# A change to a kernel

A Trainium2 kernel in Tile. Each change is traced through the code before it is run; then its result is given, and at the end why.

## The inputs

From the reference program:

~~~python
D_MODEL = 1024
BATCH = 1
SEQ = 1024
DEPTH = 2
N_META = 16
HEAD_DIM = 64
A_Q_HEADS = D_MODEL // HEAD_DIM
A_KV_HEADS = A_Q_HEADS // 4
IDX_HEADS = 8
IDX_DIM = 64
B_HEADS = D_MODEL // HEAD_DIM
D_FF = 4 * D_MODEL
BLOCK = 128
TOPK_MAX = 256
ROPE_THETA = 10000.0
EPS = 1e-6
N_A = DEPTH // 2
N_B = DEPTH - N_A
A_Q_W = A_Q_HEADS * HEAD_DIM
A_KV_W = A_KV_HEADS * HEAD_DIM
IDX_Q_W = IDX_HEADS * IDX_DIM
A_SPLITS = (A_Q_W, A_Q_W + A_KV_W, A_Q_W + 2 * A_KV_W,
            A_Q_W + 2 * A_KV_W + IDX_Q_W, A_Q_W + 2 * A_KV_W + IDX_Q_W + IDX_DIM)
A_IN_W = A_SPLITS[-1] + IDX_HEADS
B_W = B_HEADS * HEAD_DIM
KV_IN_W = 2 * B_W + B_HEADS
kernel_name = "yoco_dsa_fox_hybrid"
_drawn_inputs = setup_inputs
def setup_inputs(seed: int = 0) -> dict:
    key = jax.random.key(seed)
    ks = jax.random.split(key, 18)
    def dense(k, shape, fan_in, scale=1.0):
        return jax.random.normal(k, shape, jnp.float32) * (scale * fan_in ** -0.5)
    def gain(k, shape):
        return 1.0 + 0.02 * jax.random.normal(k, shape, jnp.float32)
    kv_kv = dense(ks[11], (D_MODEL, 2 * B_W), D_MODEL)
    kv_f = dense(ks[17], (D_MODEL, B_HEADS), D_MODEL, 0.25)
    return {
        "x": jax.random.normal(ks[0], (BATCH, SEQ, D_MODEL), jnp.float32),
        "meta_tokens": jax.random.normal(ks[1], (N_META, D_MODEL), jnp.float32),
        "attn_norm": gain(ks[2], (DEPTH, D_MODEL)),
        "mlp_norm": gain(ks[3], (DEPTH, D_MODEL)),
        "mlp_w1": dense(ks[4], (DEPTH, D_MODEL, D_FF), D_MODEL),
        "mlp_w2": dense(ks[5], (DEPTH, D_FF, D_MODEL), D_FF),
        "a_w_in": dense(ks[6], (N_A, D_MODEL, A_IN_W), D_MODEL),
        "a_q_gain": gain(ks[7], (N_A, HEAD_DIM)),
        "a_k_gain": gain(ks[8], (N_A, HEAD_DIM)),
        "a_w_out": dense(ks[9], (N_A, A_Q_W, D_MODEL), A_Q_W),
        "kv_norm": gain(ks[10], (D_MODEL,)),
        "kv_w": jnp.concatenate([kv_kv, kv_f], axis=1),
        "kv_f_bias": jax.random.uniform(ks[12], (B_HEADS,), jnp.float32, 1.0, 4.0),
        "kv_k_gain": gain(ks[13], (HEAD_DIM,)),
        "b_w_q": dense(ks[14], (N_B, D_MODEL, B_W), D_MODEL),
        "b_q_gain": gain(ks[15], (N_B, HEAD_DIM)),
        "b_w_out": dense(ks[16], (N_B, B_W, D_MODEL), B_W),
    }
def setup_inputs(seed=0):
    import zlib
    import numpy as np
    out = dict(_drawn_inputs(seed))
    spreads = {}
    factors = {'attn_norm': 3.578,
     'a_q_gain': 8.0,
     'a_k_gain': 8.0,
     'kv_norm': 8.0,
     'kv_k_gain': 8.0,
     'b_q_gain': 8.0}
    for name, (base, spread) in spreads.items():
        noise = np.random.default_rng([zlib.crc32(name.encode()), seed]).standard_normal(out[name].shape)
        drawn = base * np.exp(spread * noise) if base else spread * noise
        out[name] = __import__('jax').numpy.asarray(drawn.astype(out[name].dtype))
    for name, factor in factors.items():
        out[name] = (out[name] * factor).astype(out[name].dtype)
    return out
~~~

## The kernel

This version passes the check below. Parts that the changes do not touch are left out, as marked.

~~~python
import math
from contextlib import ExitStack
from itertools import islice
import concourse.bass as bass
import concourse.tile as tile
from concourse import mybir
from concourse.masks import make_identity
from concourse._compat import with_exitstack
F32 = mybir.dt.float32
F32R = mybir.dt.float32r
I32 = mybir.dt.int32
AF = mybir.ActivationFunctionType
OP = mybir.AluOpType
PSUM = bass.MemoryType.PSUM
P = 128
D = 1024
NK = D // P
SEQ = 1024
NMETA = 16
T = SEQ + NMETA
NB = SEQ // P
NW = NB + 1
HD = 64
AH = 16
# ... lines 25 to 28 left out
EPS = 1e-6
# ... lines 30 to 33 left out
CH_A = ((0, 348), (348, 346), (694, 346))
CH_Q = ((NMETA, 342), (NMETA + 342, 342), (NMETA + 684, 340))
CH_B = ((NMETA, 512), (NMETA + 512, 512))
CH_V = ((0, NMETA + 256), (NMETA + 256, 256), (NMETA + 512, 256), (NMETA + 768, 256))
SQW = 348
HMAX = T // 2
# ... lines 40 to 42 left out
ROPE_POOL = tuple(f"q{i}" for i in range(8)) + ("k0", "k1")
# ... lines 44 to 47 left out
L = [NMETA + P * (b + 1) for b in range(NB)]
# ... lines 49 to 55 left out
WIN = [(0, NMETA)] + [(NMETA + P * b, P) for b in range(NB)]
VWIN = [(P * b, P) for b in range(NB)] + [(SEQ, NMETA)]
# ... lines 58 to 83 left out
def trunk(ctx: ExitStack, tc: tile.TileContext, x, meta_tokens, attn_norm, mlp_norm, mlp_w1, mlp_w2,
          a_w_in, a_q_gain, a_k_gain, a_w_out, kv_norm, kv_w, kv_f_bias, kv_k_gain,
# ... lines 86 to 89 left out
    cst = ctx.enter_context(tc.tile_pool(name="cst", bufs=1))
    psum = {}
    def open_banks(name, sizes=None):
        psum.pop("wide", None)
        psum["n"] = sizes or {"ps": 4, "pt": 3, "po": 1, "pw": 2}
        psum["p"] = tc.alloc_tile_pool(name=name, bufs=1, space=PSUM, reuse_waits="tile")
    open_banks("psa", {"ps": 2, "pw": 3})
    wp = ctx.enter_context(tc.tile_pool(name="wp", bufs=2))
    big = ctx.enter_context(tc.tile_pool(name="big", bufs=1))
    n_ps = [0]
    def wide():
        n_ps[0] += 1
        return psum["p"].tile([P, 1024], F32, tag="pw", name=f"ps{n_ps[0]}", bufs=psum["n"].get("pw", 2))
    def bank(tag="ps"):
        if tag == "ps" and "wide" in psum:
            if not psum["wide"]:
                t = wide()
                psum["wide"] += [t[:, 512:], t[:, 0:512]]
            return psum["wide"].pop()
        n_ps[0] += 1
        tag = tag if tag in psum["n"] else "ps"
        return psum["p"].tile([P, 512], F32, tag=tag, name=f"ps{n_ps[0]}", bufs=psum["n"][tag])
    nc.scalar.preload_act_table_set("natural_log_exp_and_others")
    ident = cst.tile([P, P], F32, name="ident")
    make_identity(nc, ident)
# ... lines 115 to 123 left out
    nc.vector.memset(ones, -0.5 / D)
    eps = cst.tile([P, 1], F32, name="eps")
    nc.vector.memset(eps, EPS)
    gains = cst.tile([P, 6], F32, name="gains")
    G_AQ, G_AK, G_BK, G_BQ = (gains[:, i:i + 1] for i in range(4))
    ng = cst.tile([P, 4, NK], F32, name="ng")
    def copy(dst, src, scale=1.0):
        nc.scalar.activation(dst, src, AF.Copy, scale=scale)
    def f32(ap):
        return ap.bitcast(F32)
    def split(hi, lo, src, pool=False):
        copy(hi, src)
        (nc.gpsimd if pool else nc.vector).tensor_tensor(lo, src, f32(hi), OP.subtract)
    n_w = [0]
    def w_tiles():
        n_w[0] += 1
        i = n_w[0]
        return (wp.tile([P, NK, P], F32, tag="wr", name=f"wr{i}"), wp.tile([P, NK, P], F32R, tag="wh", name=f"wh{i}"),
                wp.tile([P, NK, P], F32R, tag="wl", name=f"wl{i}"))
    def weights(w, c0, n, r0=0, gain=None, pool=False):
        raw, wh, wl = w_tiles()
        nc.sync.dma_start(raw[:, :, 0:n], w[r0:r0 + D, c0:c0 + n].rearrange("(k p) m -> p k m", p=P))
        if gain is not None:
            nc.gpsimd.tensor_tensor(raw[:, :, 0:n], raw[:, :, 0:n],
                                    gain.rearrange("p (k o) -> p k o", o=1).to_broadcast([P, NK, n]), OP.mult)
        split(wh[:, :, 0:n], wl[:, :, 0:n], raw[:, :, 0:n], pool)
        return wh, wl
    def wide_weights(w, c0, gain=None):
        out_ = []
        for half in range(2):
            raw, wh, wl = (t.rearrange("p k m -> p (k m)").rearrange("p (k m) -> p k m", k=NK // 2) for t in w_tiles())
            nc.sync.dma_start(raw, w[half * 512:half * 512 + 512, c0:c0 + 256].rearrange("(k p) m -> p k m", p=P))
            if gain is not None:
                g = gain[:, 4 * half:4 * half + 4]
                nc.gpsimd.tensor_tensor(raw, raw, g.rearrange("p (k o) -> p k o", o=1).to_broadcast([P, NK // 2, 256]),
                                        OP.mult)
# ... lines 160 to 168 stand in the diff
                    nc.tensor.matmul(o[0:n, 0:m], a[:, k, 0:n], b[:, k, s:s + m],
                                     start=(k == 0 and j == 0), stop=(k == NK - 1 and j == 2))
            if k == NK - 1:
                evac([(o, s, m) for o, (s, m) in zip(outs, chunks)])
            yield
    def gemm_c(w, c0, n, xh, xl, chunks, evac, gain=None, pool=False, fine=False):
        wh, wl = weights(w, c0, n, 0, gain, pool)
        post = None
        for s, m in chunks:
            o = bank()
            for k in range(NK):
                for j, (a, b) in enumerate(((wh, xh), (wh, xl), (wl, xh))):
                    nc.tensor.matmul(o[0:n, 0:m], a[:, k, 0:n], b[:, k, s:s + m],
                                     start=(k == 0 and j == 0), stop=(k == NK - 1 and j == 2))
                if fine and k in (2, 5):
                    if post is not None:
                        post()
                        post = None
                    yield
            if post is not None:
                post()
            post = evac(o, s, m)
            yield
        if post is not None:
            post()
    def gemm_v(w, c0, xh, xl, evac, gain=None):
        ws = wide_weights(w, c0, gain)
        for t, (t0, n) in enumerate(VWIN):
            o = bank()
            for half, (wh, wl) in enumerate(ws):
                for k in range(NK // 2):
                    for j, (a, b) in enumerate(((xh, wh), (xl, wh), (xh, wl))):
                        nc.tensor.matmul(o[0:n, 0:256], a[:, 4 * half + k, t0:t0 + n], b[:, k, :],
                                         start=(half == 0 and k == 0 and j == 0),
                                         stop=(half == 1 and k == NK // 2 - 1 and j == 2))
            evac(t, n, o)
            yield
    def weave(*gs):
        live = [[g[0], g[1], 0, g[2] if len(g) > 2 else 1.0] for g in gs]
# ... lines 208 to 212 left out
    def run(g):
        for _ in g:
            pass
    def pump(g, n):
        for _ in range(n):
            if next(g, "end") == "end":
                return False
        return True
    def chain(*gs):
        for g in gs:
            yield from g
    def newton(y, v, y2):
        nc.vector.scalar_tensor_tensor(y2, v, -0.5 * EPS, y2, OP.add, OP.mult)
        nc.vector.scalar_tensor_tensor(y, y2, 1.5, y, OP.add, OP.mult)
    def rsqrt_small(v, y, y2):
        nc.scalar.activation(y2, v, AF.Ln)
        nc.scalar.activation(y, y2, AF.Exp, scale=-0.5)
        nc.vector.tensor_tensor(y2, y, y, OP.mult)
        nc.vector.tensor_tensor(y2, y2, v, OP.mult)
        nc.vector.tensor_scalar(y2, y2, -0.5, 1.5, OP.mult, OP.add)
# ... lines 233 to 264 stand in the diff
    s3 = big.tile([P, IH, T], F32R, tag="A", name="qis")
    scb = big.tile(FULL, F32, tag="B", name="sc")
    sc = scb.rearrange("p k t -> p (k t)")
    spare = sc[:, SC_W:]
    eqb, rank = spare[:, 0:T], spare[:, T:2 * T]
    wi = spare[0:IH, T:2 * T]
    ajunk = spare[:, 2 * T:2 * T + L[6] // 2].bitcast(mybir.dt.bfloat16)
    sqa = spare[:, 2 * T + L[6] // 2:3 * T + L[6] // 2]
    bias0 = sqa
    def scs(b):
        return sc[:, SC_OFF[b]:SC_OFF[b] + L[b]]
    att_in = tc.alloc_tile_pool(name="att_in", bufs=1, reuse_waits="tile")
    tri = att_in.tile([P, P], F32, name="tri")
    nc.vector.memset(tri, 0.0)
    nc.gpsimd.affine_select(out=tri, in_=tri, pattern=[[-1, P]], compare_op=OP.is_ge, fill=NEG,
                            base=0, channel_multiplier=1)
    xst = att_in.tile([P, NW, AG, P], F32, tag="va", name="xst")
    ka = att_in.tile([P, AG // 2, T], F32, name="ka")
    s8 = att_in.tile([P, 3, NW * AH], F32, name="s8")
    xp = tc.alloc_tile_pool(name="xp", bufs=1, reuse_waits="tile")
    xh = xp.tile(FULL, F32R, name="xh")
    xl = xp.tile(FULL, F32R, name="xl")
# ... lines 287 to 289 left out
    gB, xsq = ka[:, 0, 0:D], ka[:, 1, 0:D]
    x_st = att_in.tile([P, NW, 4], F32, name="x_st")
    def prenorm():
        for t, (t0, n) in enumerate(WIN):
            xt = vaf[:, t % 4 * D:t % 4 * D + D]
            nc.sync.dma_start(xt[0:n], x_rows(t))
            if t == 0:
                nc.sync.dma_start(gB, attn_norm[0:1, :].to_broadcast([P, D]))
            ss, v, y, y2 = (x_st[0:n, t, i:i + 1] for i in range(4))
            nc.scalar.activation(xsq[0:n], xt[0:n], AF.Square, accum_out=ss)
            nc.scalar.activation(v, ss, AF.Ln, bias=eps[0:n], scale=1.0 / D)
            nc.scalar.activation(y, v, AF.Exp, scale=-0.5)
            nc.vector.tensor_scalar(v, ss, -0.5 / D, None, OP.mult)
# ... lines 303 to 305 left out
            pt = wide().rearrange("p (k q) -> p k q", k=NK)
            for k in range(NK):
                nc.tensor.transpose(pt[:, k, 0:n], xt[0:n, k * P:(k + 1) * P], ident[0:n, 0:n])
            split(xh[:, :, t0:t0 + n], xl[:, :, t0:t0 + n], pt[:, :, 0:n])
            yield
    w_in = a_w_in[0]
    with tc.tile_pool(name="inw", bufs=2, reuse_waits="tile") as iw:
        rc = iw.tile([P, T], F32, name="rc", bufs=1)
        rs = iw.tile([P, T], F32, name="rs", bufs=1)
        def rope(src, dst, rows, name, s, m):
            rot = iw.tile([P, HWID], F32, tag="rot", name=f"rot{name}_{s}", bufs=3)[0:rows, 0:m]
            src, c, sn = src[0:rows, 0:m], rc[0:rows, s:s + m], rs[0:rows, s:s + m]
            for q in range(0, rows, 32):
                o = q ^ 32
                nc.sync.dma_start(rot[q:q + 32], src[o:o + 32])
            nc.gpsimd.tensor_tensor(rot, rot, sn, OP.mult)
            nc.gpsimd.tensor_tensor(src, src, c, OP.mult)
            (nc.gpsimd if name in ROPE_POOL else nc.vector).tensor_tensor(dst, src, rot, OP.add)
        trifar = iw.tile([P, P], F32, name="trifar", bufs=1)
# ... lines 325 to 327 left out
        kih = iw.tile([P, T], F32R, name="kih", bufs=1)
        kil = iw.tile([P, T], F32R, name="kil", bufs=1)
        wsg = iw.tile([P, NB, IH], F32, name="wsg", bufs=1)
        wab = iw.tile([P, NB, IH], F32, name="wab", bufs=1)
        def raw_tile(name, s):
            return iw.tile([P, HWID], F32, tag="raw", name=f"raw_{name}_{s}", bufs=5)
        def ends(s):
            return s == CH_A[-1][0]
        def ki_evac(o, s, m):
            raw = raw_tile("ki", s)
            cs = slice(s, s + m)
            copy(raw[0:HD, 0:m], o[0:HD, 0:m])
            copy(wi[:, cs], o[HD:HD + IH, 0:m])
            rope(raw, raw[0:HD, 0:m], HD, "ki", s, m)
            split(kih[0:HD, cs], kil[0:HD, cs], raw[0:HD, 0:m])
# ... lines 343 to 346 left out
            def post():
                wt = bank("pt")
                for b in bs:
                    t0 = NMETA + P * b
                    nc.tensor.transpose(wt[:, b * IH:b * IH + IH], wi[:, t0:t0 + P], ident[0:IH, 0:IH])
                wv = wt[:, b0 * IH:b1 * IH].rearrange("p (b h) -> p b h", h=IH)
                sg, ab = wsg[:, b0:b1], wab[:, b0:b1]
                nc.vector.tensor_scalar(sg, wv, 0.0, 2.0, OP.is_ge, OP.mult)
                nc.vector.tensor_scalar(sg, sg, -1.0, None, OP.add)
                nc.vector.scalar_tensor_tensor(ab, wv, IH ** -0.5 * HD ** -0.5, sg, OP.mult, OP.mult)
            return post
        def qi_evac(mi):
            def evac(o, s, m):
                raw = raw_tile(f"qi{mi}", s)
                copy(raw[:, 0:m], o[:, 0:m])
                rope(raw, raw[:, 0:m], P, f"qi{mi}", s, m)
                e, o = s3[:, 2 * mi, s:s + m], s3[:, 2 * mi + 1, s:s + m]
                r0, r1 = raw[0:HD, 0:m], raw[HD:P, 0:m]
                copy(e[0:HD], r0)
                copy(o[HD:P], r1)
                nc.vector.tensor_tensor(e[HD:P], r0, f32(e[0:HD]), OP.subtract)
                nc.vector.tensor_tensor(o[0:HD], r1, f32(o[HD:P]), OP.subtract)
            return evac
# ... lines 370 to 376 stand in the diff
                return post
            return evac
        def v_evac(t, n, o):
            split(va[0:n, t, :, 0:HD], va[0:n, t, :, HD:P], o[0:n, 0:KW].rearrange("p (g d) -> p g d", d=HD))
        rqb, qas = [], []
        def q_evac(mi):
            def evac(o, s, m):
                raw = raw_tile(f"q{mi}", s)
                nc.scalar.activation(sqa[:, s:s + m], o[:, 0:m], AF.Square)
                copy(raw[:, 0:m], o[:, 0:m], G_AQ)
                if mi == 0 and s == 0:
                    qas.append(big.tile(FULL, F32, tag="A", name="qa"))
                rope(raw, qas[0][:, mi, s:s + m], P, f"q{mi}", s, m)
                if not ends(s):
                    return None
                def post():
                    for t, (t0, n) in enumerate(WIN):
                        nc.tensor.matmul(rqb[0][:, t * AH + 2 * mi:t * AH + 2 * mi + 2], sqa[:, t0:t0 + P], sel2,
                                         start=True, stop=True)
                return post
            return evac
        def scores(b):
            sb = scs(b)
            t0 = NMETA + P * b
            for h in range(IH):
                for cs in pairs_of(L[b]):
# ... lines 403 to 405 left out
                    for i, (s1, _) in enumerate(cs):
                        nc.tensor.matmul(o[:, i, 0:m], s3[:, h, t0:t0 + P], kih[:, s1:s1 + m], start=True, stop=False)
                        nc.tensor.matmul(o[:, i, 0:m], s3[:, h, t0:t0 + P], kil[:, s1:s1 + m], start=False, stop=True)
                    tm = o[:, 0:c, 0:m]
                    nc.scalar.activation(tm, tm, AF.Relu, scale=wab[:, b, h:h + 1])
                    dst = sb[:, s:s + c * m].rearrange("p (c q) -> p c q", c=c)
                    if h == 0:
                        nc.vector.tensor_scalar(dst, tm, wsg[:, b, h:h + 1], None, OP.mult)
                    else:
                        nc.vector.scalar_tensor_tensor(dst, tm, wsg[:, b, h:h + 1], dst, OP.mult, OP.add)
# ... lines 416 to 423 left out
        def count(b, dst, th, op):
            nc.vector.tensor_scalar(eqb[:, 0:L[b]], scs(b), th, None, op, OP.add, accum_out=dst[:, b:b + 1])
# ... lines 426 to 433 left out
        def threshold(b0, b1):
            bs = slice(b0, b1)
# ... lines 436 to 447 left out
            for bit in range(30, -1, -1):
                nxt = (1 << (bit - 1)) if bit else 0
                cf = cand[:, cur].bitcast(F32)
                for b in on_act:
                    nc.scalar.activation(ajunk[:, 0:L[b]], scs(b), AF.Sign, bias=cf[:, b:b + 1], scale=-1.0,
# ... lines 453 to 487 left out
        def a_gemm(c0, n, evac, chunks=CH_A, fine=False, pool=True):
            return gemm_c(w_in, c0, n, xh, xl, chunks, evac, pool=pool, fine=fine)
        QI = QW + 2 * KW
        def index(c):
            yield from a_gemm(QI + 512, HD + IH, ki_evac, CH_A[c:c + 1])
            for mi in range(IH // 2):
                yield from a_gemm(QI + mi * P, P, qi_evac(mi), CH_A[c:c + 1], pool=False)
        pre = prenorm()
        pump(pre, 4)
# ... lines 497 to 500 left out
        weave((index(2), 5), (chain(*[scores(b) for b in range(2, 5)]), 12))
        for i, g in enumerate((a_q_gain[0], a_k_gain[0], kv_k_gain, b_q_gain[0])):
            for half in range(2):
                nc.sync.dma_start(gains[HD * half:HD * half + HD, i:i + 1], g.rearrange("(p o) -> p o", o=1))
        va = att_in.tile([P, NW, AG, P], F32R, tag="va", name="va")
        nc.gpsimd.memset(f32(va[:, NB]), 0.0)
        weave((chain(*[scores(b) for b in range(5, NB)]), 12),
              (gemm_v(w_in, QW + KW, xh, xl, v_evac), 9))
        psum["p"].release()
        open_banks("psb")
        rqb.append(bank("po"))
        thr = threshold(2, NB)
        weave((islice(thr, 34), 34),
              (chain(*[a_gemm(QW + mi * P, P, k_evac(mi), fine=True) for mi in range(2)],
# ... lines 515 to 517 left out
        nc.vector.tensor_scalar(rv, rqb[0][:, 0:NW * AH], EPS, None, OP.add)
        rsqrt_small(rv, ry, ry2)
# ... lines 520 to 522 left out
        nc.vector.memset(bias0[:, 0:NMETA], 0.0)
        nc.vector.tensor_copy(bias0[:, NMETA:L[0]], tri)
# ... lines 525 to 528 left out
    for i, g in enumerate((mlp_norm[0], mlp_norm[1], kv_norm, attn_norm[1])):
        nc.sync.dma_start(ng[:, i, :], g.rearrange("(k p) -> p k", p=P), allow_slow_non_contiguous=True)
    with tc.tile_pool(name="atw", bufs=2, reuse_waits="tile") as aw:
        ks1 = aw.tile([P, AG, 2, T - KA], F32R, name="ks1", bufs=1)
        pbuf = [aw.tile([P, T], F32, name=f"pb{i}", bufs=1) for i in range(8)]
        pm = aw.tile([NMETA, AH * NMETA + P], F32, name="pm", bufs=1)
# ... lines 535 to 537 left out
        thm = aw.tile([NMETA, 2, AH * NMETA], F32R, name="thm", bufs=1)
        qsm = aw.tile([P, AH, NMETA], F32R, name="qsm", bufs=1)
        qs_ = [aw.tile([P, AH, P], F32R, name=f"qs{i}", bufs=1) for i in range(2)]
        ks0 = aw.tile([P, AG, 2, KA], F32R, name="ks0", bufs=1)
        def k_stack(ks, s, e):
            for g in range(AG):
                p0_, p1_ = HD * (g % 2), HD * (g % 2) + HD
                o0, o1 = HD - p0_, P - p0_
                d = slice(s % KA, s % KA + e - s)
                split(ks[p0_:p1_, g, 0, d], ks[p0_:p1_, g, 1, d], ka[p0_:p1_, g // 2, s:e])
                nc.sync.dma_start(f32(ks[o0:o1, g, :, d]), f32(ks[p0_:p1_, g, :, d]))
        def q_stack(t0, qs):
            qb = qa[:, :, t0:t0 + qs.shape[-1]]
            copy(qs[0:HD, 0::2], qb[0:HD])
            copy(qs[HD:P, 1::2], qb[HD:P])
            eng = nc.vector if t0 < L[1] else nc.gpsimd
            eng.tensor_tensor(qs[HD:P, 0::2], qb[0:HD], f32(qs[0:HD, 0::2]), OP.subtract)
            eng.tensor_tensor(qs[0:HD, 1::2], qb[HD:P], f32(qs[HD:P, 1::2]), OP.subtract)
            return qs
        k_stack(ks0, 0, L[1])
        def pv_out(po, g, t0, n, name):
            pov = po[:, 0:4 * n].rearrange("p (i e q) -> p i e q", i=2, e=2)
            for c0, e in ((0, 0), (HD, 1)):
                dst = qa[c0:c0 + HD, 2 * g:2 * g + 2, t0:t0 + n]
                copy(dst, pov[HD - c0:P - c0, :, e])
                nc.vector.tensor_tensor(dst, dst, pov[c0:c0 + HD, :, e], OP.add)
        def meta_block():
            qs = q_stack(0, qsm)
            o = bank()
            M = NMETA
            for h in range(AH):
# ... lines 569 to 572 left out
            p3 = pm[:, 0:AH * M].rearrange("p (h s) -> p h s", s=M)
            o3 = o[0:M, 0:AH * M].rearrange("p (h s) -> p h s", s=M)
            st = aw.tile([M, 2, AH], F32, name="stm", bufs=1)
            tb = tri[0:M, 0:M].rearrange("p (o s) -> p o s", o=1).to_broadcast([M, AH, M])
            def bc(a):
                return a.rearrange("p (h o) -> p h o", o=1).to_broadcast([M, AH, M])
            nc.vector.tensor_tensor(p3, o3, bc(sp8[0:M, 0:AH]), OP.mult)
            nc.vector.tensor_tensor(p3, p3, tb, OP.add)
            nc.vector.reduce_max(st[:, 0], p3, axis=mybir.AxisListType.X)
            nc.vector.tensor_tensor(p3, p3, bc(st[:, 0]), OP.subtract)
            nc.scalar.activation(p3, p3, AF.Exp)
# ... lines 584 to 587 left out
            pt = bank()
            for h in range(AH):
                nc.tensor.transpose(pt[:, h * M:h * M + M], pm[:, h * M:h * M + P], ident[0:M, 0:M])
            th = thm
            split(th[:, 0], th[:, 1], pt[0:M, 0:AH * M])
            yield
            for g in range(AG):
                po = bank()
# ... lines 596 to 605 left out
        def unit(b, g, qs, pr):
            n = L[b]
            bias = bias0 if b == 0 else scs(b)
            mx = aw.tile([P, 4], F32, tag="mx", name=f"mx{b}_{g}")
            nm = aw.tile([P, 4, 4], F32, tag="nm", name=f"nm{b}_{g}", bufs=3)
            w = (b + 1) * AH + 4 * g
# ... lines 612 to 615 left out
            def low(j, o, s, m, init, dst):
                nc.vector.tensor_tensor_reduce(pr[j][:, s:s + m], o, bias[:, s:s + m], sn8[:, w + j:w + j + 1],
                                               init, OP.add, OP.min, dst)
            pr += p_tiles(AG * b + g, b)
            main = min(n, 1024)
            if n > main:
                o = bank("pt")
# ... lines 623 to 628 left out
            for j in range(4):
                h = 4 * g + j
                o = bank() if main <= 512 else wide()
# ... lines 632 to 638 left out
                if j % 2:
                    pair = slice(j - 1, j + 1)
                    for i in (j - 1, j):
                        nc.scalar.activation(pr[i][:, 0:n], pr[i][:, 0:n], AF.Exp, bias=nm[:, 1, i:i + 1],
                                             scale=-1.0, accum_out=nm[:, 2, i:i + 1])
# ... lines 644 to 652 left out
        def pv_stream(units):
            steps = [(b, g, pr, kb) for b, g, pr in units for kb in range(b + 2)]
            ths = {}
            def front(i):
                b, g, pr, kb = steps[i]
                c0 = P * kb
                rest = kb == b + 1
                rows, q0 = (NMETA, Q0) if rest else (P, 0)
                n = P - q0
                pt = bank("pt")
# ... lines 663 to 682 left out
            for i, (b, g, pr, kb) in enumerate(steps):
# ... lines 684 to 689 left out
                dst = po.rearrange("p (j q) -> p j q", j=4)[:, :, P - n:]
                src = th[0:rows, :, 0:4 * n].rearrange("p v (j q) -> p v j q", j=4)
# ... lines 692 to 722 left out
    ep = tc.alloc_tile_pool(name="ep", bufs=1, reuse_waits="tile")
    def mean_square(acc, chunks):
        for s, m in chunks:
            ss = bank()
            nc.tensor.matmul(ss[:, 0:m], ones, acc[:, s:s + m], start=True, stop=True)
            nc.vector.tensor_scalar(acc[:, s:s + m], ss[:, 0:m], -2.0, EPS, OP.mult, OP.add)
# ... lines 729 to 733 left out
    def normed(h, s0, H, half, gain, y, st, ops):
        a = s0 + half * H
        for j in range(4):
            for i in range(2):
                k = j + 4 * i
                dst = st[i][:, j, 0:H]
                nc.vector.scalar_tensor_tensor(dst, h[:, k, a:a + H], gain[:, k:k + 1], y[:, a:a + H], OP.mult, OP.mult)
                hi, lo = ops[i]
                split(hi[:, j], lo[:, j], dst)
            yield
    def project_out(att, w, h, s0, H, gain, resid, y, st, ops, name):
        pcs = pieces(H)
        with tc.tile_pool(name=f"op{name}", bufs=1, reuse_waits="tile") as op:
# ... lines 747 to 752 left out
            sq = ep.tile([P, 2, HMAX], F32, tag="sq", name=f"osq{name}")
            def out_evac(half, mi):
                a = s0 + half * H
                def evac(outs):
# ... lines 757 to 773 left out
            def rnorm(half):
                a = s0 + half * H
                q, t = sq[:, (NK - 1) % 2, 0:H], sq[:, NK % 2, 0:H]
                for s, m in pcs:
                    ss = bank("pt")[:, 0:m]
                    ln, yy, tt = q[:, s:s + m], y[:, a + s:a + s + m], t[:, s:s + m]
# ... lines 780 to 789 left out
            def part(half, mi):
                ah, al, _ = hl[half]
# ... lines 792 to 812 left out
    def x_transposed(spare):
        for t, (t0, n) in enumerate(WIN):
            xt = spare[:, t % 2 * D:t % 2 * D + D]
            nc.sync.dma_start(xt[0:n], x_rows(t))
            for c in range(2):
                pt = bank().rearrange("p (j q) -> p j q", j=4)
# ... lines 819 to 821 left out
                copy(ht[:, 4 * c:4 * c + 4, t0:t0 + n], pt[:, :, 0:n])
    A11, A12, S1, S2, S3, S4, A22 = range(7)
    def mlp(att, w_out, h, layer, s0, H, tag, gain, resid, after):
# ... lines 825 to 828 left out
        with tc.tile_pool(name=f"st{layer}", bufs=1, reuse_waits="tile") as sp:
# ... lines 830 to 835 left out
            project_out(att, w_out, h, s0, H, gain, resid, y, st, [ops[A11], ops[A12]], "ao"[layer])
            psum["p"].release()
            with tc.tile_pool(name=f"mlp{layer}", bufs=1, reuse_waits="tile") as mp, \
                    tc.tile_pool(name=f"psm{layer}", bufs=1, space=PSUM, reuse_waits="tile") as pm_:
                n_acc = [0]
                free, tag_of = [0, 1, 2, 3], {}
                def accum():
                    n_acc[0] += 1
                    t = pm_.tile([P, 2, 512], F32, tag=f"acc{free[0]}", name=f"ac{layer}_{n_acc[0]}")
# ... lines 845 to 854 left out
                def prepare(*os):
                    for o in os:
                        for j in range(4):
                            x1, x2, u = (st[i][:, j, 0:H] for i in range(3))
                            if o == S1:
                                nc.vector.tensor_tensor(u, u, y[:, b:b + H], OP.mult)
                                src = u
                            elif o == S2:
                                nc.vector.tensor_tensor(x1, u, x1, OP.subtract)
                                src = x1
                            elif o == S4:
                                nc.vector.tensor_tensor(x2, x2, x1, OP.subtract)
                                src = x2
                            elif o == S3:
                                nc.vector.scalar_tensor_tensor(u, h[:, j + 4, b:b + H], gain[:, j + 4:j + 5], y[:, b:b + H],
                                                               OP.mult, OP.mult)
                                nc.vector.tensor_tensor(x1, u, x1, OP.subtract)
                                src = x1
                            else:
                                src = u
                            split(ops[o][0][:, j], ops[o][1][:, j], src)
                q11 = ep.tile([P, 2, HMAX], F32, tag="sq", name=f"q11_{layer}")
# ... lines 877 to 879 left out
                def w_op(src):
                    i = n_g[0]
                    n_g[0] += 1
                    g = wp.tile([P, 2, 4, P], F32R, tag=("wh", "wl")[i % 2], name=f"g{layer}_{i}", bufs=2)
                    split(g[:, 0], g[:, 1], src)
                    return g[:, 0], g[:, 1]
                raws = {}
                def w_raw(n):
                    if n >= NPAIR:
                        n -= NPAIR
                        blk, m = n // 4, n % 4
                        src = w2[blk * D:blk * D + D, m * 256:m * 256 + 256].rearrange("(j t p) m -> t p j m", t=2, p=P)
                        n += NPAIR
                    else:
                        src = w1[:, n * 256:n * 256 + 256].rearrange("(t j p) m -> t p j m", t=2, p=P)
                    pool, tg = (mp, "raw1") if n % 3 == 2 else (wp, "wr")
                    r1 = pool.tile([P, 4, 256], F32, tag=tg, name=f"ra{layer}_{n}", bufs=1 + (pool is wp))
                    r2 = mp.tile([P, 4, 256], F32, tag="raw2", name=f"rb{layer}_{n}", bufs=3)
                    nc.sync.dma_start(r1, src[0])
                    nc.sync.dma_start(r2, src[1])
                    raws[n] = r1[:, :, 0:P], r1[:, :, P:], r2[:, :, 0:P], r2[:, :, P:]
                def w_sum(n, a, c):
                    (nc.vector if n < 2 else nc.gpsimd).tensor_tensor(c, a, c, OP.subtract)
                    return c
                def product(t, g, x_, start, stop):
                    (wh, wl), (xh, xl) = g, x_
                    for j in range(4):
                        for v, (a, c) in enumerate(((wh, xh), (wh, xl), (wl, xh))):
                            for i, (o, m) in enumerate(pcs):
# ... lines 909 to 913 left out
                def out(n, o, src):
                    nc.sync.dma_start(rdr[n // 4, o, :, n % 4, :], src)
# ... lines 916 to 918 left out
                def add(dst, t):
                    nc.vector.tensor_tensor(dst, dst, pv(t), OP.add)
# ... lines 921 to 935 left out
                def refresh(n, o):
# ... lines 937 to 939 left out
                    nb = 3 if blk == 0 else 6
                    for hh in range(2):
                        k = 2 * ORDER.index(o) + hh
                        split(ops[o][0][:, 2 * hh:2 * hh + 2], ops[o][1][:, 2 * hh:2 * hh + 2], loads.pop((blk, k)))
                        if k + nb < 14:
                            fetch(blk, k + nb)
                def pair(n):
# ... lines 947 to 950 left out
                    def sums(k):
                        if k == 2:
                            t[1] = w_sum(n, b12, b11)
                        elif k == 3:
                            t[2] = w_sum(n, b22, t[1])
                        elif k == 5:
                            t[3] = w_sum(n, b22, b12)
                        elif k == 6:
# ... lines 959 to 971 left out
                    def p1():
                        product(a, op(0), ops[A11], True, False)
                        if up:
                            copy(sv(u1), pv(a))
# ... lines 976 to 993 left out
                    def p6():
                        c = t["c"]
                        product(a, op(3), ops[S2], False, False)
                        if up:
                            copy(sv(q(1)), pv(c))
                            copy(sv(q(0)), pv(a))
# ... lines 1000 to 1024 left out
                    def p4():
                        product(a, op(6), ops[A22], False, True)
                        if up:
# ... lines 1028 to 1033 left out
                            nc.scalar.activation(c21, c21, AF.Square)
                            nc.vector.tensor_tensor(s1, c21, u3, OP.add)
                            out(n, S1, s1)
                            nc.vector.tensor_tensor(s2, s1, u1, OP.subtract)
                            nc.vector.tensor_tensor(c21, u1, c21, OP.subtract)
                            out(n, S3, c21)
                            out(n, S2, s2)
                            nc.gpsimd.tensor_tensor(u2, u2, s2, OP.subtract)
# ... lines 1042 to 1052 left out
                t2 = op_tile(ep, "xl", f"opb{layer}", 2)
# ... lines 1054 to 1079 left out
        open_banks(f"ps{layer}")
    ht = big.tile(FULL, F32, tag="B", name="ht")
    xb = {}
    hsp = tc.dram_tile([P, NK, T], F32, name="hsp")
    def to_b(mp, accum, mi):
        if mi == 0:
            xb["acc"] = ep.tile([P, T], F32, tag="acc", name="acc1")
            nc.scalar.activation(xb["acc"], ht[:, mi], AF.Square)
        else:
            sq = ep.tile([P, T], F32, tag="sq", name=f"fsq{mi}")
            nc.scalar.activation(sq, ht[:, mi], AF.Square)
            nc.gpsimd.tensor_tensor(xb["acc"], xb["acc"], sq, OP.add)
        nc.sync.dma_start(hsp[:, mi, NMETA:], ht[:, mi, NMETA:])
    mlp(qa, a_w_out[0], ht, 0, 0, T // 2, "A", ng[:, 0], x_transposed, to_b)
    vb_ = xb["acc"]
    xb["h"] = big.tile(FULL, F32R, tag="A", name="xhb")
    xb["l"] = ep.tile(FULL, F32R, tag="xl", name="xlb")
    for k in range(NK):
        split(xb["h"][:, k], xb["l"][:, k], ht[:, k])
    xh, xl = xb["h"], xb["l"]
    cdr = tc.dram_tile([AH, T], F32, name="cdr")
# ... lines 1101 to 1114 stand in the diff
            nc.vector.tensor_scalar(zz, zz, fb[F0:F1], None, OP.add)
            nc.vector.scalar_tensor_tensor(cc, zz, -1.0, zz, OP.mult, OP.min)
            nc.scalar.activation(cc, cc, AF.Exp)
            nc.scalar.activation(cc, cc, AF.Ln, bias=1.0)
            nc.vector.scalar_tensor_tensor(zz, zz, 0.0, cc, OP.min, OP.subtract)
            nc.vector.tensor_tensor_scan(cc, zz, zz, 0.0, OP.add, OP.min)
            nc.vector.tensor_scalar(cc, cc, -8.0, None, OP.mult)
            nc.sync.dma_start(cdr, cc)
        def c_columns():
            ct = bank()
            for b in range(NB):
# ... lines 1126 to 1145 stand in the diff
            return sqb[:, i * SQW:i * SQW + SQW]
        def bk_evac(mi):
# ... lines 1148 to 1154 stand in the diff
            def evac(o, s, m):
                if s == 0:
# ... lines 1157 to 1163 stand in the diff
            pt = bank().rearrange("p (j q) -> p j q", j=4)
# ... lines 1165 to 1179 stand in the diff
        def k_gemm(t):
            return gemm_c(kv_w, t * P, P, xh, xl, CH_A, bk_evac(t), gain=G_KV, fine=True)
        def v_gemm(t):
# ... lines 1183 to 1189 stand in the diff
            t = h // 2
            a0, a1 = HD * (h % 2), HD * (h % 2) + HD
            o0, o1 = HD - a0, P - a0
            ks = bw.tile([P, 2, K0], F32R, tag="bk0", name=f"bk0{h}")
            split(ks[a0:a1, 0], ks[a0:a1, 1], kr[t][a0:a1, 0:K0])
            nc.sync.dma_start(f32(ks[o0:o1]), f32(ks[a0:a1]))
            cb = bw.tile([P, T], F32, tag="bcb", name=f"bcb{h}", bufs=1)
            nc.sync.dma_start(cb, cdr[h:h + 1, :].to_broadcast([P, T]))
            return ks, cb, stage_q(h, 0)
        def stage_1(h):
            t = h // 2
            a0, a1 = HD * (h % 2), HD * (h % 2) + HD
            o0, o1 = HD - a0, P - a0
            ks = bw.tile([P, 2, 512], F32R, tag="bk1", name=f"bk1{h}", bufs=1)
            split(ks[a0:a1, 0], ks[a0:a1, 1], kr[t][a0:a1, K0:])
            nc.sync.dma_start(f32(ks[o0:o1]), f32(ks[a0:a1]))
            return ks, stage_q(h, 1)
        def stage_q(h, half):
            a0, a1 = HD * (h % 2), HD * (h % 2) + HD
            o0, o1 = HD - a0, P - a0
            qs = bw.tile([P, 512], F32R, tag=f"bq{half}", name=f"bq{h}_{half}", bufs=1)
            q = qb_[a0:a1, h // 2, NMETA + 512 * half:NMETA + 512 * half + 512]
            copy(qs[a0:a1], q)
            nc.vector.tensor_tensor(qs[o0:o1], q, f32(qs[a0:a1]), OP.subtract)
            return qs
        def fox_unit(h, half, st, pr):
            mx = bw.tile([P, 4, 4], F32, tag="bmx", name=f"bmx{h}_{half}")
            nm = bw.tile([P, 4, 4], F32, tag="bnm", name=f"bnm{h}_{half}", bufs=3)
# ... lines 1218 to 1220 left out
            for j in JORD:
                b = 4 * half + j
                n = L[b]
                pr[j] = pj = bw.tile([P, n], F32, tag=f"bp{b}", name=f"bp{b}_{h}", bufs=BPB[b])
# ... lines 1225 to 1228 left out
                for ci, (s, m) in enumerate(cs):
                    o = bank()
# ... lines 1231 to 1235 left out
                    dst = nm[:, 0, j:j + 1] if ci == len(cs) - 1 else mx[:, j, ci:ci + 1]
                    nc.vector.tensor_tensor_reduce(pj[:, s:s + m], o[:, 0:m], pj[:, s:s + m], -(HD ** -0.5),
                                                   -FAR if ci == 0 else mx[:, j, ci - 1:ci], OP.add, OP.min, dst)
                    yield
                if j in (JORD[1], JORD[3]):
                    j = j - j % 2 + 1
                    pair = slice(j - 1, j + 1)
                    for i in (j - 1, j):
                        nc.scalar.activation(pr[i], pr[i], AF.Exp, bias=nm[:, 0, i:i + 1], scale=-1.0,
# ... lines 1245 to 1249 left out
        def whole_b(h, i):
            w = WHOLE_B if h >= AH - 2 else 0
            return i * w % 8 + w >= 8
        def fox_stream(units):
            steps = [(h, half, pr, kb) for h, half, pr in units for kb in range(4 * half + 5)]
            ths = {}
            def front(i):
                h, half, pr, kb = steps[i]
                rows = P
                c0 = 0 if kb == 0 else NMETA + P * (kb - 1)
                j0 = max(0, kb - 1 - 4 * half)
                pt = bank("pt")
                for j in range(j0, 4):
                    nc.tensor.transpose(pt[:, j * P:j * P + P], pr[j][:, c0:c0 + P], ident)
                full = whole_b(h, i)
                th = bw.tile([P, 2, 512], F32 if full else F32R, tag="bth", name=f"bth{h}_{half}_{kb}", bufs=LOOKB + 1)
                if full:
                    copy(th[0:rows, 0, j0 * P:], pt[0:rows, j0 * P:])
                else:
                    split(th[0:rows, 0, j0 * P:], th[0:rows, 1, j0 * P:], pt[0:rows, j0 * P:])
                ths[i] = th, rows, j0
            for i in range(LOOKB):
                front(i)
            for i, (h, half, pr, kb) in enumerate(steps):
                if i + LOOKB < len(steps):
                    front(i + LOOKB)
                if kb == 0:
                    po = bank("po")
                th, rows, j0 = ths.pop(i)
                last = 4 * half + 4
                v_kb = vst[h // 2][0:rows, kb, h % 2, :]
                if whole_b(h, i):
                    nc.tensor.matmul(po[:, j0 * P:], f32(v_kb), th[0:rows, 0, j0 * P:], start=kb == 0, stop=kb == last)
                else:
                    for v in range(2):
                        nc.tensor.matmul(po[:, j0 * P:], v_kb, th[0:rows, v, j0 * P:],
                                         start=(kb == 0 and v == 0), stop=(kb == last and v == 1))
                if kb == last:
                    a0, a1 = HD * (h % 2), HD * (h % 2) + HD
                    c0 = NMETA + 512 * half
                    dst = qb_[a0:a1, h // 2, c0:c0 + 512]
                    copy(dst, po[HD - a0:P - a0])
                    nc.vector.tensor_tensor(dst, dst, po[a0:a1], OP.add)
                yield
        units = [(h, half, []) for h in range(AH) for half in range(2)]
# ... lines 1295 to 1298 left out
        for u, (h, half, pr) in enumerate(units):
# ... lines 1300 to 1302 left out
            elif h + 1 < AH:
                st[h + 1] = [stage_0(h + 1)]
            if half == 0 and h % 2 == 0:
                if u:
                    run(fill)
# ... lines 1308 to 1317 left out
        run(pvs)
    h2 = big.tile(FULL, F32, tag="A", name="h2")
    for mi in range(NK):
        nc.sync.dma_start(h2[:, mi, NMETA:], hsp[:, mi, NMETA:])
    def to_out(mp, accum, mi):
        ot = mp.tile([P, NB, P], F32, tag="raw2", name=f"ot{mi}", bufs=3)
        pt = accum()
        for j in range(NB):
            t0 = NMETA + P * j
            nc.tensor.transpose(pt[:, j // 4, (j % 4) * P:(j % 4) * P + P], h2[:, mi, t0:t0 + P], ident)
        for half in range(2):
            copy(ot[:, 4 * half:4 * half + 4], pt[:, half].rearrange("p (j q) -> p j q", j=4))
        nc.sync.dma_start(out[:, mi * P:mi * P + P].rearrange("(b p) d -> p b d", p=P), ot)
    mlp(qb_, b_w_out[0], h2, 1, NMETA, SEQ // 2, "B", ng[:, 1], None, to_out)
    ep.release()
    psum["p"].release()
_INS = ["x", "meta_tokens", "attn_norm", "mlp_norm", "mlp_w1", "mlp_w2", "a_w_in", "a_q_gain", "a_k_gain",
        "a_w_out", "kv_norm", "kv_w", "kv_f_bias", "kv_k_gain", "b_w_q", "b_q_gain", "b_w_out"]
# ... lines 1336 to 1364 left out
~~~

## The check

Each version is built for the chip and then run in the instruction-level simulator with its race detector on. The run must end, and the outputs must be finite and agree with the reference within bounds. A version can fail by a data race, a semaphore race, a deadlock, NaN or inf, wrong values, a read of memory that it has not written, or a refusal by the build. The simulator fills memory that was never written with NaN and refuses most reads of bytes that still belong to an earlier tile. Tile gives a tile its slot at its first write; tiles of one tag take their slots in the order in which the code first writes them, while other ready work may be reordered; a deadlock over slots is found when the kernel is built.

## Change 1, to the kernel above

~~~diff
--- before.py
+++ after.py
@@ -160,9 +160,9 @@
             split(wh, wl, raw)
             out_.append((wh, wl))
         return out_
-    def gemm(w, c0, n, xh, xl, chunks, evac, r0=0, gain=None, pool=False):
+    def gemm(w, c0, n, xh, xl, chunks, evac, r0=0, gain=None, pool=False, tag=None):
         wh, wl = weights(w, c0, n, r0, gain, pool)
-        outs = [bank("pt" if n_w[0] % 2 else "ps") for _ in chunks]
+        outs = [bank(tag or ("pt" if n_w[0] % 2 else "ps")) for _ in chunks]
         for k in range(NK):
             for j, (a, b) in enumerate(((wh, xh), (wh, xl), (wl, xh))):
                 for o, (s, m) in zip(outs, chunks):
@@ -233,32 +233,29 @@
         nc.vector.tensor_tensor(y, y, y2, OP.mult)
     n_hn = [0]
     HWID = SQW
-    def head_norm(hp, o, s, m, gain, dst, sqt, nb, ee=None):
+    def head_norm(hp, o, s, m, gain, dst, sqt, r=None, raw=False):
         n_hn[0] += 1
         i = n_hn[0]
         src = o[:, 0:m]
         sq = sqt[:, 0:m]
+        if r is not None:
+            nc.vector.tensor_tensor(dst, src, r[:, s:s + m], OP.mult)
+        elif raw:
+            copy(dst, src)
+        if raw or r is not None:
+            src = dst
         nc.scalar.activation(sq, src, AF.Square)
-        return lambda: head_norm_rest(hp, i, src, sq, s, m, gain, dst, nb, ee)
-    def head_norm_rest(hp, i, src, sq, s, m, gain, dst, nb, ee):
-        ss = bank("pt" if ee is None else "ps")
+        return lambda: head_norm_rest(hp, i, src, sq, s, m, gain, dst, r)
+    def head_norm_rest(hp, i, src, sq, s, m, gain, dst, r):
+        ss = bank("pt" if r is None else "ps")
         nc.tensor.matmul(ss[:, 0:m], sel, sq, start=True, stop=True)
         v = ss[:, 0:m]
         ln = hp.tile([P, HWID], F32, tag="ln", name=f"ln{i}", bufs=1)[:, 0:m]
         y = hp.tile([P, HWID], F32, tag="y", name=f"y{i}", bufs=1)[:, 0:m]
-        if ee is None:
-            nc.scalar.activation(ln, v, AF.Ln, bias=eps, scale=-2.0)
-        else:
-            vs = sq
-            nc.vector.tensor_tensor(vs, v, ee[:, s:s + m], OP.add)
-            nc.scalar.activation(ln, vs, AF.Ln, scale=-2.0)
+        nc.scalar.activation(ln, v, AF.Ln, bias=eps, scale=-2.0)
         nc.scalar.activation(y, ln, AF.Exp, scale=-0.5)
-        if ee is None:
-            nc.scalar.activation(ln, y, AF.Square)
-            nc.vector.scalar_tensor_tensor(ln, v, -0.5 * EPS, ln, OP.add, OP.mult)
-        else:
-            nc.gpsimd.tensor_tensor(ln, y, y, OP.mult)
-            nc.vector.tensor_tensor(ln, vs, ln, OP.mult)
+        nc.scalar.activation(ln, y, AF.Square)
+        nc.vector.scalar_tensor_tensor(ln, v, -0.5 * EPS, ln, OP.add, OP.mult)
         nc.vector.scalar_tensor_tensor(y, ln, 1.5, y, OP.add, OP.mult)
         nc.vector.scalar_tensor_tensor(dst, src, gain, y, OP.mult, OP.mult)
     FULL = [P, NK, T]
@@ -370,7 +367,7 @@
         def k_evac(mi):
             def evac(o, s, m):
                 raw = raw_tile(f"k{mi}", s)
-                rest = head_norm(iw, o, s, m, G_AK, raw[:, 0:m], sqa[:, s:], 1)
+                rest = head_norm(iw, o, s, m, G_AK, raw[:, 0:m], sqa[:, s:])
                 def post():
                     rest()
                     rope(raw, ka[:, mi, s:s + m], P, f"k{mi}", s, m)
@@ -1101,14 +1098,12 @@
     G_KV, G_ATT = ng[:, 2], ng[:, 3]
     with tc.tile_pool(name="bw", bufs=2, reuse_waits="tile") as bw:
         F0, F1 = 96, 112
-        rt = bw.tile([P, 3, NW], F32, name="rt", bufs=1)
-        rtok = rt[:, 1]
         cq = bw.tile([P, NB, AH], F32, name="cq", bufs=1)
         sqb = ep.tile([P, T], F32, tag="sq", name="sqb")
         z = bw.tile([P, T], F32, tag="kr", name="z")
         c8 = bw.tile([P, T], F32, tag="kr", name="c8")
         fb = bw.tile([P, 1], F32, name="fb", bufs=1)
-        zz, cc, vv, yy = z[F0:F1], c8[F0:F1], vb_[F0:F1], sqb[F0:F1]
+        zz, cc, yy = z[F0:F1], c8[F0:F1], vb_[F0:F1]
         def f_evac(outs):
             for o, s, m in outs:
                 nc.vector.tensor_tensor(zz[:, s:s + m], o[F0:F1, 0:m], yy[:, s:s + m], OP.mult)
@@ -1126,20 +1121,8 @@
                 t0 = NMETA + P * b
                 nc.tensor.transpose(ct[:, b * AH:b * AH + AH], cc[:, t0:t0 + P], ident[F0:F1, F0:F1])
             copy(cq, ct[:, 0:NB * AH].rearrange("p (b h) -> p b h", h=AH), -1.0)
-        forget = gemm(kv_w, 2 * D + AH - F1, F1, xh, xl, CH_A, f_evac, gain=G_KV)
+        forget = gemm(kv_w, 2 * D + AH - F1, F1, xh, xl, CH_A, f_evac, gain=G_KV, tag="pt")
         pump(forget, NK - 1)
-        nc.sync.dma_start(fb[F0:F1], kv_f_bias.rearrange("(p o) -> p o", o=1))
-        mean_square(vb_, CH_A)
-        for c in range(3):
-            pt = bank().rearrange("p (j q) -> p j q", j=4)
-            for j in range(3):
-                t0, n = WIN[3 * c + j]
-                nc.tensor.transpose(pt[:, j, :], vb_[:, t0:t0 + P], ident)
-            nc.vector.tensor_copy(rt[:, 0, 3 * c:3 * c + 3], pt[:, 0:3, 0])
-        rsqrt_small(rt[:, 0], rt[:, 1], rt[:, 2])
-        rsqrt_small(vv, yy, zz)
-        nc.vector.tensor_scalar(vb_, vb_, -0.5 * EPS, None, OP.mult)
-        run(forget)
         kr = {}
         def sq_tile():
             i = n_hn[0] % 2
@@ -1148,7 +1131,7 @@
             def evac(o, s, m):
                 if s == 0:
                     kr[mi] = bw.tile([P, T], F32, tag="kr", name=f"kr{mi}")
-                return head_norm(bw, o, s, m, G_BK, kr[mi][:, s:s + m], sq_tile(), 2, vb_)
+                return head_norm(bw, o, s, m, G_BK, kr[mi][:, s:s + m], sq_tile(), vb_)
             return evac
         vst = {}
         def bv_evac(t):
@@ -1157,7 +1140,7 @@
                     vst[t] = bw.tile([P, NW, 2, P], F32R, tag="bvs", name=f"bvs{t}")
                     nc.gpsimd.memset(f32(vst[t][:, 0]), 0.0)
                 raw = sqb[:, 2 * SQW:2 * SQW + m]
-                copy(raw, o[:, 0:m])
+                nc.vector.tensor_tensor(raw, o[:, 0:m], vb_[:, s:s + m], OP.mult)
                 return lambda: v_rest(t, raw, s, m)
             return evac
         def v_rest(t, raw, s, m):
@@ -1165,15 +1148,15 @@
             ws = [(w, t0, n) for w, (t0, n) in enumerate(WIN) if s <= t0 < s + m]
             for j, (w, t0, n) in enumerate(ws):
                 nc.tensor.transpose(pt[0:n, j, :], raw[:, t0 - s:t0 - s + n], ident)
-            for j, (w, t0, n) in enumerate(ws):
-                src = pt[0:n, j].rearrange("p (i d) -> p i d", i=2)
-                hi, lo = vst[t][0:n, w, :, 0:HD], vst[t][0:n, w, :, HD:P]
-                copy(hi, src, rtok[0:n, w:w + 1])
-                nc.vector.scalar_tensor_tensor(lo, src, rtok[0:n, w:w + 1], f32(hi), OP.mult, OP.subtract)
+            vt = vst[t].rearrange("p w i d -> p (w i) d")
+            for j0, j1, n in ((0, 1, NMETA), (1, 3, P)) if s == 0 else ((0, len(ws), P),):
+                src = pt[0:n, j0:j1].rearrange("p w (i d) -> p (w i) d", i=2)
+                w = slice(2 * ws[j0][0], 2 * ws[j1 - 1][0] + 2)
+                split(vt[0:n, w, 0:HD], vt[0:n, w, HD:P], src)
         qb_ = big.tile(FULL, F32, tag="B", name="qb")
         def bq_evac(mi):
             def evac(o, s, m):
-                return head_norm(bw, o, s, m, G_BQ, qb_[:, mi, s:s + m], sq_tile(), 2, vb_)
+                return head_norm(bw, o, s, m, G_BQ, qb_[:, mi, s:s + m], sq_tile(), vb_)
             return evac
         def q_gemm(t):
             return gemm_c(b_w_q[0], t * P, P, xh, xl, CH_Q, bq_evac(t), gain=G_ATT, fine=True)
@@ -1183,7 +1166,19 @@
             return gemm_c(kv_w, D + t * P, P, xh, xl, CH_V, bv_evac(t), gain=G_KV, fine=True)
         def qkv(t):
             return chain(q_gemm(t), k_gemm(t), v_gemm(t))
-        run(chain(q_gemm(0), k_gemm(0)))
+        q0, k0 = q_gemm(0), k_gemm(0)
+        pump(q0, 3)
+        pump(k0, 3)
+        nc.sync.dma_start(fb[F0:F1], kv_f_bias.rearrange("(p o) -> p o", o=1))
+        mean_square(vb_, CH_A)
+        nc.scalar.activation(c8, vb_, AF.Ln)
+        nc.scalar.activation(z, c8, AF.Exp, scale=-0.5)
+        nc.vector.tensor_tensor(c8, z, z, OP.mult)
+        nc.vector.tensor_tensor(c8, c8, vb_, OP.mult)
+        nc.vector.tensor_scalar(c8, c8, -0.5, 1.5, OP.mult, OP.add)
+        nc.vector.tensor_tensor(vb_, z, c8, OP.mult)
+        run(forget)
+        run(chain(q0, k0))
         c_columns()
         run(v_gemm(0))
         def stage_0(h):
~~~

### Trace

1. The diff, hunk by hunk.
 - `gemm` gains `tag`, which selects the PSUM tag of `outs`.
 - `head_norm` loses `nb`/`ee` and gains `r`/`raw`. With `r` it writes `dst = src * r` in the evacuation and squares `dst`. `head_norm_rest` takes "pt" or "ps" by `r`, and has one Ln/Square path with `eps`.
 - `k_evac` drops one argument and passes no `r`.
 - The "bw" set-up drops `rt`/`rtok`, and `yy` now views `vb_`.
 - `forget` runs with `tag="pt"`. The block with `fb`, `mean_square`, the transposes, both `rsqrt_small` calls and `run(forget)` goes away here.
 - `bk_evac` and `bq_evac` pass `vb_` as `r`. `bv_evac` multiplies by `vb_`. `v_rest` splits by ranges of windows.
 - At the end `q0`, `k0` are created and pumped 3 each. Then come `fb`, `mean_square`, a full-width rsqrt through `c8` and `z`, `run(forget)`, and the rest of `q0`, `k0`.

2. `gemm` with `tag="pt"`: `CH_A` has three chunks, so `outs` takes three "pt" banks. `open_banks(f"ps{layer}")` passes no sizes, so "pt" has 3, "ps" 4, "po" 1. The three stay held until `f_evac`. Does anything between ask for "pt"? `bank()` for q0/k0 and `mean_square` use "ps", and `head_norm_rest` with `r` also uses "ps". The first "pt" request that could follow would come after `run(forget)`. No cycle here on the printed lines.

3. `head_norm` operands: `nc.vector.tensor_tensor(dst, src, r[:, s:s + m], OP.mult)` reads one PSUM operand and one SBUF operand, and writes SBUF. The Trainium skill's PSUM page lets VectorE take at most one tensor input from PSUM, so this is legal. In `k_evac` (`r=None`, `raw=False`) `src` stays the PSUM bank and the code equals the former `ee is None` path. It closes.

4. `f_evac`: `zz = z[96:112]`, `o[96:112]`, `yy = vb_[96:112]`, one start partition throughout. The value needed is 1/rms, which `vb_` holds once the new block has finished. `run(forget)` stands after that block, so this read is in the right place.

5. How far does `pump(q0, 3)` go? In `gemm_c` with `fine=True`, each chunk yields after k=2, after k=5, and after `post = evac(o, s, m)`. The first `next` ends at k=2, the second at k=5. The third runs k=6 and 7, skips `post` (None), calls `evac(o, s, m)` and then yields. So three pumps include the evacuation of chunk 0; only the deferred `post` remains. The same holds for `k0`.

6. What does the evacuation touch at that point? For q0 it writes `qb_[:, 0, 16:358]` from `o * vb_[:, 16:358]`. `vb_` is `xb["acc"]`, accumulated by `to_b` as sums of squares per partition. `mean_square(vb_, CH_A)` and the rsqrt come later in the code, and dependencies follow code order. So this multiply reads raw sums of squares, which differ from partition to partition. The head norm divides by one figure per head and token and cannot cancel a factor that varies within a head. Chunk 0 of q0 and of k0 would be finite but wrong. That is one fault.

7. The k0 evacuation also opens a tile: `if s == 0: kr[mi] = bw.tile([P, T], F32, tag="kr", name=f"kr{mi}")`, and `head_norm` writes `kr[0][:, 0:348]` at once. Which tiles share tag "kr"? `z`, `c8` and every `kr{mi}`. None passes `bufs`, so the pool's `bufs=2` gives two slots.

8. The order of first writes. Before the change: `zz` was written in `rsqrt_small(vv, yy, zz)`, then `cc` on the way through `forget`, and `kr0` third, waiting only for `z`, which ends in the scan. After the change, has `z` or `c8` been written before k0's third pump? `forget` was pumped `NK - 1` = 7 times. It yields once per k, and `evac` runs only at k=7 in the eighth `next`, so `f_evac` has not written `zz`. The `tile()` calls for `z` and `c8` stand earlier but take no slot. The first writes are therefore `kr0` (slot one), then `c8` in `nc.scalar.activation(c8, vb_, AF.Ln)` (slot two), then `z` in `nc.scalar.activation(z, c8, AF.Exp, scale=-0.5)`.

9. Can `z` get a slot? It needs `kr0` or `c8` to be released.
 - `c8` is read by that very instruction, and later written by `nc.vector.tensor_tensor(c8, z, z, OP.mult)`, which needs `z`. It is also used through `cc` in the forget tail and read by `c_columns()`. Its last use lies behind `z`.
 - `kr0` is written by chunks 1 and 2 in `run(chain(q0, k0))`, whose multiplies read the final `vb_ = z * c8`. It is read by `split(ks[a0:a1, 0], ks[a0:a1, 1], kr[t][a0:a1, 0:K0])` in `stage_0`. Its release lies behind `z` as well.
 Both holders wait on `z`, and `z` waits on either. Could reordering let `z` in ahead of `kr0`? First writes within one tag follow the code's order, and `z`'s write reads `c8` in any case, so no schedule breaks the cycle. This is a slot deadlock, found when the kernel is built.

10. The remaining places, briefly. In `v_rest`, for `s == 0` the chunk is 272 wide, so `ws` has windows 0, 1, 2 and the ranges (0,1,16), (1,3,128). For s=272, `ws` has two windows: (0,2,128). Merged indices `2*w` to `2*w+2` match `p (w i) d`. `split` reads PSUM on ScalarE for `hi` and on VectorE for `lo`, with `pool=False`. It closes.
 The old transposes through `rt` served only `rtok`, and `bv_evac` now applies `vb_` before the transpose, so no reader is left without a writer. `vb_` is complete before `run(v_gemm(0))`.
 `c8` and `z` are written over the full [128, 1040] before they are read, so none of the new whole-tile reads touches unwritten bytes. The scan `tensor_tensor_scan(cc, zz, zz, ...)` reads `zz` after `f_evac` writes all three chunks.

11. Weighing. Two faults come from the third pump. The premature `vb_` read would show up only as wrong values in a run. The three tiles of "kr" in two slots stop the kernel while it is being built, on every schedule, so that one is met first. Forecast: the build reports a deadlock over the slots of tag "kr", with `z` waiting on `kr0` and `c8`.

Verdict before the run: it deadlocks (chance of passing: 3 in 100).

### Result

The version deadlocked.

~~~text
DeadlockException: Deadlock detected!
Tile h2_22406 (needed by I-22407, InstDMACopy from kernel.py::1316) is waiting for a slot of tag 'A' of pool 'big' (bufs=1); all of that tag's slots are held by xhb_14790.
Tile bvs2_16802 (needed by I-16803, InstMemset from kernel.py::1141) is waiting for a slot of tag 'bvs' of pool 'bw' (bufs=2); all of that tag's slots are held by bvs0_15206, bvs1_15865.
Tile z_14814 (needed by I-14971, InstActivation from kernel.py::1175) is waiting for a slot of tag 'kr' of pool 'bw' (bufs=2); all of that tag's slots are held by c8_14815, kr0_14957.
Tile wh48_15327 (needed by I-15331, InstActivation from kernel.py::131) is waiting for a slot of tag 'wh' of pool 'wp' (bufs=2); all of that tag's slots are held by wh46_14926, wh47_15175.
Tile wr50_15798 (needed by I-15801, InstDMACopy from kernel.py::145) is waiting for a slot of tag 'wr' of pool 'wp' (bufs=2); all of that tag's slots are held by wr48_15326, wr49_15559.
If the tiles on a line above must be live at the same time, raise bufs= for their tag or give some of them another tag.
  line 1356, in kernel: with _tile.TileContext(nc) as tc:
~~~

## Trying a fix

Steps 8 and 9 found this: z_14814 waits at line 1175 while c8_14815 and kr0_14957 hold both "kr" slots. Step 6's premature read of `vb_` has the same origin, the third pump. The repair tried here stops both gemms before their first evacuation.

~~~diff
--- before.py
+++ after.py
@@ -1168,6 +1168,6 @@
             return chain(q_gemm(t), k_gemm(t), v_gemm(t))
         q0, k0 = q_gemm(0), k_gemm(0)
-        pump(q0, 3)
-        pump(k0, 3)
+        pump(q0, 2)
+        pump(k0, 2)
         nc.sync.dma_start(fb[F0:F1], kv_f_bias.rearrange("(p o) -> p o", o=1))
         mean_square(vb_, CH_A)
~~~

Two pumps end at k=5, so no evacuation precedes the final `vb_`. `c8` and `z` take the slots first; `kr0` comes third and needs only the release of `z` after the scan. Two of four "ps" banks stay held, leaving two for `mean_square`. The third weight tile in two slots waits for the last matmuls of `forget`, which need neither `z` nor `vb_`. What remains is a hidden fault in values. Chance of passing: 90 in 100.

The patched version passed the check.

The run confirms that two pumps remove the slot cycle and that no fault in values showed; the patched version was not run on a chip. The patch cures the fault and keeps the change: both gemms still start ahead of `mean_square`. It gives up the last two k steps of chunk 0 there. A separate "kr" slot or tag alone would leave the premature `vb_` read. Neither line was tested alone; by the code only `pump(k0, 2)` bears on the slots, since the evacuation of `q0` opens no tile of tag "kr".

## Why change 1 failed

A tile takes its slot at its first write, and tiles of one tag are first written in code order, as the check states; two slots serve three tiles only if an early holder can be released without the third. Before the change `rsqrt_small(vv, yy, zz)` and `run(forget)` stood ahead of `run(chain(q_gemm(0), k_gemm(0)))`, so `z` and `c8` were written before `kr0`, and the scan let `z` go.

On a chip. The build stops while the instructions are being ordered, so no program exists and nothing reaches a chip.

The trace in hindsight. Step 5 decided it by counting that the third pump includes the evacuation; steps 8 and 9 hold, and the result settles step 9's question whether reordering could let `z` in. The wrong values of step 6 never showed, because the build stopped first; in the patched version both evacuations stand behind the final `vb_`. Step 2's count of "pt" banks agrees with the patched version, which was built and ran to its end.

To carry over. When a generator is pumped part way ahead of other code, count its yields to see which evacuation runs, then list the first writes of each tag in code order against `bufs` and check whether at least one holder can be released without the tile that waits.
